# A change to a kernel

A Trainium2 kernel in Tile for eight cores. Each change is traced through the code before it is run; then its result is given, and at the end why.

## The inputs

From the reference program:

~~~python
D_MODEL = 1024
BATCH = 1
SEQ = 256
DEPTH = 2
HEAD_DIM = 64
N_HEADS_DIFF = 8
N_HEADS_MOBA = 8
DIFF_HALF = HEAD_DIM // 2
MOBA_BLOCK = 256
MOBA_TOPK = 3
MOBA_Q_CHUNK = 64
ATTN_Q_BLOCK = 128
GMLP_CHUNK = 128
GMLP_GROUPS = 8
GMLP_WIDTH = 512
CONV_CH = 512
CONV_KERNEL = 31
D_FF = -(-8 * D_MODEL // (3 * 256)) * 256
ROPE_THETA = 10000.0
EPS = 1e-6
N_EVEN = (DEPTH + 1) // 2
N_ODD = DEPTH // 2
EVEN_IN = 3 * N_HEADS_DIFF * HEAD_DIM + 3 * N_HEADS_MOBA * HEAD_DIM
EVEN_OUT = (N_HEADS_DIFF + N_HEADS_MOBA) * HEAD_DIM
ODD_IN = 2 * GMLP_WIDTH + 2 * CONV_CH
ODD_OUT = GMLP_WIDTH + CONV_CH
kernel_name = "hybrid_diffattn_moba_gmlp_conformer_block"
_first_inputs = setup_float32
_narrow_inputs = setup_float32
~~~

## The kernel

This version passes the check below. Parts that the changes do not touch are left out, as marked.

~~~python
import math
import numpy as np
import ml_dtypes
import concourse.bass as bass
from concourse import mybir
BF = mybir.dt.bfloat16
F16 = mybir.dt.float16
F32 = mybir.dt.float32
AF = mybir.ActivationFunctionType
ALU = mybir.AluOpType
AX = mybir.AxisListType
G8 = [list(range(8))]
EPS = 1e-6
# ... lines 14 to 16 left out
    A = ("core_a", "core_b", "hbm")
# ... lines 18 to 27 left out
        "conv_ln_g": (None, A),
        "conv_ln_b": (None, A),
    }
def _rope(dim):
    inv = 1.0 / (10000.0 ** (np.arange(0, dim, 2, dtype=np.float32) / np.float32(dim)))
    ang = np.arange(256, dtype=np.float32)[:, None] * inv[None, :].astype(np.float32)
    return np.cos(ang).astype(np.float32), np.sin(ang).astype(np.float32)
# ... lines 35 to 42 stand in the diff
    ET = mybir.EngineType
    with tc.sbuf_pool(name="sb", bufs=1) as sb, tc.psum_pool(name="ps", bufs=1) as ps:
        cnt = [0]
        def T(shape, dt, name):
            cnt[0] += 1
            return sb.tile(shape, dt, name=f"{name}_{cnt[0]}")
        def B(h, bank, dt=F32):
            cnt[0] += 1
            n = 512 if dt == F32 else 1024
            return ps.tile([128, n], dt, name=f"p{bank}{h}_{cnt[0]}", tag=f"{bank}{h}", bufs=1)
        last = {}
        def MM(out, lhsT, rhs, start, stop):
            last["pe"] = PE.matmul(out, lhsT, rhs, start=start, stop=stop)
        def TR(out, in_, ident):
            last["pe"] = PE.transpose(out, in_, ident)
        x_in = ins["x"][0]
        xr = [T([128, 1024], BF, f"xr{h}") for h in range(2)]
# ... lines 60 to 67 stand in the diff
        mneg, mnegT = mneg2[:, 128:256], mnegT2[:, 128:256]
        lamv = T([128, 4, 32], BF, "lamv")
        xres = T([128, 2, 128], BF, "xres")
        wo = [T([128, 8, 128], BF, f"wo{l}") for l in range(2)]
        sg = T([64, 1], BF, "sg")
        gown = T([128, 3], BF, "gown")
        fi = [T([128, 8, 2, 352], BF, f"fi{l}") for l in range(2)]
# ... lines 75 to 81 left out
        idn = np.eye(128, dtype=np.float32)
        c16 = np.zeros((128, 704), np.float32)
        msk = np.where(np.arange(128)[None, :] <= np.arange(128)[:, None], 0.0, NEG)
        c16[:, 128:256] = msk
        c16[:, 384:512] = msk.T
        c16[:, 512:640] = np.triu(np.ones((128, 128)))
        c16[:, 640:704] = np.tile(np.eye(64), (2, 1))
# ... lines 89 to 94 stand in the diff
            if depth and len(thr) >= depth:
                tc.add_manual_dep(i.ins, thr[-depth].ins.name, SYNC, reason="bounded loads in flight")
            if gate is not None:
                tc.add_manual_dep(i.ins, gate.ins.name, SYNC, reason="load placed beside arithmetic")
            thr.append(i)
        def load_start():
            A.dma_start(out=xr[0][:], in_=x_in[0:128, :])
            pid = SP.partition_id()
# ... lines 103 to 123 stand in the diff
        def load_xres(pid):
            load(xres[:], x_in.rearrange("(h p) c -> p h c", p=128)[:, :, bass.ds(pid * 128, 128)])
        def load_sg():
            load(sg[:], ins["diff_subln_g"][0].rearrange("(p o) -> p o", o=1))
        def load_wo(l, nm, **kw):
            for j in range(2):
                load(wo[l][64 * j:64 * j + 64], ins[nm][0, 512 * j:512 * j + 512].rearrange("(r p) c -> p r c", p=64), **kw)
        def load_gown(pid, **kw):
            load(gown[:, 0:2], ins["ffn_norm_g"].rearrange("l p -> p l")[bass.ds(pid * 128, 128), :], **kw)
            load(gown[:, 2:3], ins["attn_norm_g"][1].rearrange("(p o) -> p o", o=1)[bass.ds(pid * 128, 128), :], **kw)
        def load_fi(l, gu, k0, n, pid, **kw):
            src = ins["ffn_w_in"][l].rearrange("(k p) c -> p k c", p=128)
            load(fi[l][:, k0:k0 + n, gu, :], src[:, k0:k0 + n, bass.ds(pid * 352 + 2816 * gu, 352)], **kw)
        def load_fo(l, j, **kw):
            n = (128, 128, 96)[j]
            load(fo[l][0:n, j, :], ins["ffn_w_out"][l, 128 * j:128 * j + n, :], **kw)
        def load_ow(j, pid, **kw):
# ... lines 141 to 146 stand in the diff
            load(bsv[:], ins["gmlp_b_s"][0, 0].rearrange("(p o) -> p o", o=1))
            load(ob[:], ins["odd_b_in"].rearrange("o (g c) -> o g c", g=4)[0:1, :, bass.ds(pid * 64, 64)].partition_broadcast(128))
            for j, nm in enumerate(("gmlp_ln_g", "gmlp_ln_b", "conv_ln_g", "conv_ln_b", "conv_b")):
                load(lnp[:, j, :], ins[nm][0:1, :].partition_broadcast(128))
        epsc = T([128, 1], F32, "eps")
        epsr = T([128, 1], F32, "epsr")
        eps2 = T([128, 2], F32, "eps2")
        nhalf = T([128, 2], F32, "nhalf")
        ones = T([128, 128], BF, "ones")
        wz = T([128, 512], BF, "wz")
# ... lines 157 to 168 stand in the diff
        def setup0():
            for m in (1.0, 4.0):
                V.memset(eps8[m][:], m * EPS / 8)
            V.memset(wz[:], 0.0)
            V.memset(epsc[:], EPS)
            V.memset(epsr[:], EPS ** 0.5)
            V.memset(eps2[:, 0:1], 4 * EPS)
            V.memset(eps2[:, 1:2], EPS)
            V.memset(nhalf[:], -0.5)
# ... lines 178 to 212 stand in the diff
            ls = T([128, 2], F32, "ls")
            PL.tensor_mul(lt[:], lamv[:, 0:4:2, :], lamv[:, 1:4:2, :])
            for j in range(2):
                A.activation(lj[:, j, :], lt[:, j, :], AF.Copy, accum_out=ls[:, j:j + 1])
            le = st[0]["le"] = T([128, 2], F32, "le")
            A.activation(le[:], ls[:], AF.Exp)
        def lam_setup2():
            le = st[0]["le"]
            PL.tensor_sub(nlam[:], le[:, 1:2], le[:, 0:1])
            PL.tensor_scalar_add(nlam[:], nlam[:], -(0.8 - 0.6 * math.exp(0.0)))
        sgc = T([128, 1], F32, "sgc")
        def small_setup():
            PL.memset(sgc[64:128], 1.0)
            PL.tensor_scalar_mul(sgc[0:64], sg[:], 1.0 - (0.8 - 0.6 * math.exp(0.0)))
            PL.tensor_copy(gownf[:], gown[:])
            PL.tensor_copy(cf[:], idb)
        def warm(h, bank, n, cols=512):
            w = B(h, bank)
            for _ in range(n):
                MM(w[:, 0:cols], wz[:, 0:128], wz[:, 0:cols], True, True)
        class Half:
            def __init__(self, rc, n):
                self.rc, self.n = rc, n
            def __getitem__(self, _):
                return self.rc[:, self.n]
        class Cols:
            def __init__(self, al, n):
                self.al, self.n = al, n
            def __getitem__(self, _):
                return self.al[:, :, self.n, :]
        box = {}
        for h in range(2):
            for nm in ("ao", "hxa", "rc0", "hxb", "do", "hxc", "rc1", "al"):
                if nm == "rc1":
                    rc = T([128, 2, 8, 64], BF, f"{nm}{h}")
                    for n in range(2):
                        box[f"{nm}{h}{n}"] = Half(rc, n)
                elif nm == "al":
                    al = T([128, 8, 2, 64], BF, f"{nm}{h}")
                    for n in range(2):
                        box[f"{nm}{h}{n}"] = Cols(al, n)
                else:
                    box[f"{nm}{h}"] = T([128, 8, 128], BF, f"{nm}{h}")
            for nm in ("ssa", "ssb", "ssc"):
                box[f"{nm}{h}"] = T([128, 8, 1], F32, f"{nm}{h}")
# ... lines 258 to 266 left out
        AGP = "R p f -> S p R f"
        st = [{}, {}]
        def transpose_x(h):
            s = st[h]
            s["hT"] = T([128, 8, 128], F16, f"hT{h}")
            s["pa"], s["pb"] = B(h, "a", BF), B(h, "b", BF)
            for k in range(8):
                TR((s["pa"], s["pb"])[k // 4][:, 128 * (k % 4):128 * (k % 4) + 128], xr[h][:, 128 * k:128 * k + 128], idb)
        def evac_x(h, j):
            s = st[h]
            p = (s["pa"], s["pb"])[j][:, 0:512].rearrange("p (k s) -> p k s", k=4)
            V.tensor_mul(s["hT"][:, 4 * j:4 * j + 4, :], p, gaf[:, 4 * j:4 * j + 4].unsqueeze(2).to_broadcast([128, 4, 128]))
        def xstat(h):
            s = st[h]
            junk = T([128, 1024], BF, "junk")
            ss = T([128, 2], F32, "ss")
            A.activation(junk[:], xr[h][:], AF.Square, accum_out=ss[:, 0:1])
# ... lines 284 to 298 stand in the diff
            for k in range(8):
                MM(pv[:, 0:128], s["hT"][:, k, :], wi[:, k, 4:6, :], k == 0, k == 7)
# ... lines 301 to 387 stand in the diff
                MM(s["S"][0][:, 0:512], idb, bm(mneg2, 2), True, False)
                MM(s["S"][1][:, 0:256], idb, mneg2, True, False)
# ... lines 390 to 414 stand in the diff
            s["dg"] = T([128, 3, 128], BF, "dg")
            if h == 0:
                V.tensor_reduce(nm[:], s["S"][0][:, 0:384].rearrange("p (m k) -> p m k", m=3), axis=AX.X, op=ALU.max, negate=True)
            else:
                V.tensor_reduce(nm[:, 0:2], s["S"][0][:].rearrange("p (m k) -> p m k", m=2), axis=AX.X, op=ALU.max, negate=True)
        def smax2(h):
            s = st[h]
            nm, dg = s["nm"], s["dg"]
            if h == 0:
                A.activation(dg[:, 2, :], idb, AF.Copy, scale=nm[:, 2:3])
                for m in range(2):
                    V.tensor_scalar_mul(dg[:, m, :], idb, nm[:, m:m + 1])
            else:
                A.activation(dg[:, 1, :], idb, AF.Copy, scale=nm[:, 1:2])
                V.tensor_scalar_mul(dg[:, 0, :], idb, nm[:, 0:1])
                V.tensor_reduce(nm[:, 2:3], s["S"][1][:, 0:256], axis=AX.X, op=ALU.max, negate=True)
                V.tensor_scalar_mul(dg[:, 2, :], idb, nm[:, 2:3])
        def expo(h):
            s = st[h]
            if h == 0:
                s["P"] = T([128, 3, 128], BF, "P0")
                MM(s["E"][0][:, 0:384], ones[:], s["dg"][:].rearrange("p m q -> p (m q)"), False, True)
                A.activation(s["P"][:].rearrange("p m q -> p (m q)"), s["E"][0][:, 0:384], AF.Exp)
            else:
                s["P"] = [T([128, 2, 2, 128], BF, "P1"), T([128, 2, 128], BF, "P2")]
                for b in range(2):
                    MM(s["E"][0][:, 256 * b:256 * b + 256], ones[:], s["dg"][:, 0:2, :].rearrange("p m q -> p (m q)"), False, b == 1)
                for b in range(2):
                    MM(s["E"][1][:, 128 * b:128 * b + 128], ones[:], s["dg"][:, 2, :], False, b == 1)
                A.activation(s["P"][0][:].rearrange("p b m q -> p (b m q)"), s["E"][0][:], AF.Exp)
# ... lines 445 to 451 stand in the diff
                        w = s["P"][:, m, :]
                    else:
                        w = s["P"][0][:, b, m, :] if m < 2 else s["P"][1][:, b, :]
                    MM(po[:, 65 * m:65 * m + 65], w, vt[b][:, m // 2, :], b == 0, b == h)
        def post_a(h):
            s = st[h]
            po = s["po"][:, 0:195].rearrange("p (m d) -> p m d", m=3)
            l1, l2, l3 = (po[:, m, 64:65] for m in range(3))
# ... lines 460 to 467 left out
            s["l"] = (po, l2, l3, ll, rl, zj)
            V.tensor_mul(c[:], l1, nlam[:])
            V.tensor_scalar_mul(ll[:], epsr[:], l1)
            V.tensor_scalar_mul(a1[:], po[:, 0, 0:64], l2)
            V.tensor_scalar(out=ll[:], in0=ll[:], scalar1=l2, scalar2=None, op0=ALU.mult)
            V.scalar_tensor_tensor(out=z[:], in0=po[:, 1, 0:64], scalar=c[:], in1=a1[:], op0=ALU.mult, op1=ALU.add)
        def post_a2(h):
            s = st[h]
            po, l2, l3, ll, rl, zj = s["l"]
            z, es = s["z"], s["es"]
            V.tensor_mul(es[:, 3:4], ll[:], ll[:])
            V.scalar_tensor_tensor(out=zj[:], in0=z[:], scalar=1.0, in1=z[:], op0=ALU.mult, op1=ALU.mult, accum_out=es[:, 0:1])
            V.reciprocal(rl[:], l3)
            A.activation(es[:, 1:2], es[:, 0:1], AF.Ln, scale=1.0 / 64, bias=es[:, 3:4])
            A.activation(es[:, 2:3], es[:, 1:2], AF.Exp, scale=-0.5)
            A.activation(s["o"][:, 64:128], po[:, 2, 0:64], AF.Copy, scale=rl[:])
        def post_b(h):
# ... lines 485 to 487 left out
        def send_o(h, bank):
            s = st[h]
            pt = B(h, bank, BF)
            TR(pt[:, 0:128], s["o"][:], idb)
            s["poT"] = pt
        def send_o2(h, stream):
# ... lines 494 to 496 left out
            if stream == "ao" and h:
                V.tensor_scalar_mul(oT[:], pt[:, 0:128], sgc[:])
            elif stream == "ao":
                A.activation(oT[:], pt[:, 0:128], AF.Copy, scale=sgc[:])
            else:
                V.tensor_copy(oT[:], pt[:, 0:128])
            s["ao"] = gather(f"{stream}{h}", oT[:], AGP)
        def publish_a(h, key, gcol):
# ... lines 505 to 509 left out
        def publish_s(h, key):
# ... lines 511 to 513 left out
            A.activation(s["sqx"][:], px[:, 0:128], AF.Square)
        def publish_x(h, key):
# ... lines 516 to 518 left out
            A.activation(s["xT"][:], px[:, 0:128], AF.Copy)
        def publish_b(h, key):
            s = st[h]
            pss = B(h, "b")
            MM(pss[:, 0:1], s["sqx"][:], ones[:, 0:1], True, True)
            sv = T([128, 1], F32, "sv")
            V.tensor_copy(sv[:], pss[:, 0:1])
            s["ssx"] = gather(f"ss{key}{h}", sv[:], AGP)
        def publish_add(h, key, gcol):
# ... lines 528 to 535 left out
            A.activation(s["sqx"][:], s["xT"][:], AF.Square)
        def rnorm(h, mul):
# ... lines 538 to 540 left out
            V.scalar_tensor_tensor(out=vj[:], in0=s["ssx"][:].rearrange("p r o -> p (r o)"), scalar=mul / 1024,
                                   in1=eps8[mul][:], op0=ALU.mult, op1=ALU.add, accum_out=v[:])
            s["r"] = T([128, 1], F32, "rr")
            PL.tensor_tensor(out=s["r"][:], in0=v[:], in1=nhalf[:, 0:1], op=ALU.pow)
        def out_proj(h, l, res=True):
            s = st[h]
            px = s["px"] = B(h, "a")
            if l == 0:
                MM(px[:, 0:128], xres[:, h, :], idb, True, False)
            elif res:
                MM(px[:, 0:128], cf[:], s["xT"][:], True, False)
            for r in range(8):
                MM(px[:, 0:128], wo[l][:, r, :], s["ao"][:, r, :], not res and r == 0, r == 7)
        FC = ((0, 128), (128, 128), (256, 96))
        def ffn_g(h, l, j):
            s = st[h]
            if j == 0:
                s["pg"] = [B(h, b) for b in ("abc", "cba")[h]]
                s["t1"] = [T([128, n], BF, "t1") for _, n in FC]
            c0, n = FC[j]
            for k in range(8):
                MM(s["pg"][j][:, 0:n], s["hx"][:, k, :], fi[l][:, k, 0, c0:c0 + n], k == 0, k == 7)
        def ffn_r(h):
            s = st[h]
            s["dr"] = T([128, 128], BF, "dr")
            V.tensor_scalar(out=s["dr"][:], in0=idb, scalar1=s["r"][:], scalar2=s["r"][:], op0=ALU.mult, op1=ALU.mult)
        def ffn_gl(h, j):
# ... lines 568 to 570 left out
            A.activation(th[:], s["pg"][j][:, 0:n], AF.Tanh, scale=s["r"][:])
            V.scalar_tensor_tensor(out=s["t1"][j][:], in0=th[:], scalar=1.0, in1=s["pg"][j][:, 0:n], op0=ALU.add, op1=ALU.mult)
        def ffn_t(h, p):
            s = st[h]
            if p == 0:
                s["pt"] = [B(h, "ac"[h]), B(h, "b")]
                for j in range(2):
                    MM(s["pt"][0][:, 128 * j:128 * j + 128], s["t1"][j][:], s["dr"][:], True, True)
            else:
                MM(s["pt"][1][0:96, 0:128], s["t1"][2][:], s["dr"][:], True, True)
        def ffn_t2(h, p):
            s = st[h]
            if p == 0:
                s["tT"] = [T([128, 256], F32, "tT"), T([128, 128], F32, "tTb")]
                A.activation(s["tT"][0][:], s["pt"][0][:, 0:256], AF.Copy)
            else:
                A.activation(s["tT"][1][0:96], s["pt"][1][0:96, 0:128], AF.Copy)
# ... lines 588 to 619 left out
                V.tensor_copy(y, s["py"][0][:])
# ... lines 621 to 665 left out
        def odd_setup_dw():
            cwt = st[0]["cwt"]
            PL.tensor_mul(dw[:], i2.unsqueeze(1).to_broadcast([128, 16, 64]), cwt[:].unsqueeze(2).to_broadcast([128, 16, 64]))
        def odd_setup_b():
            pr = B(1, "d")
            MM(pr[:, 0:1], wmT[:], ones[:, 0:1], True, True)
            rs = T([128, 1], F32, "rsm")
            V.tensor_scalar_mul(rs[:], pr[:, 0:1], 0.5)
            bsf = T([128, 1], F32, "bsf")
            V.tensor_scalar_mul(bsf[:], bsv[:], 0.5)
            V.tensor_scalar(out=Bt[:], in0=lnp[:, 1, :], scalar1=rs[:], scalar2=bsf[:], op0=ALU.mult, op1=ALU.add)
        def odd_setup_c():
            PL.tensor_scalar_mul(g0h[:], lnp[:, 0, :], 0.5)
            PL.tensor_scalar_mul(lnh[:], lnp[:, 2:4, :], 0.5)
            PL.tensor_scalar_mul(cb2[:], lnp[:, 4, :], 2.0)
        def odd_proj(h, k0=0, k1=8):
            s = st[h]
            if k0 == 0:
                s["pp"] = B(h, "a")
            pp = s["pp"]
            for k in range(k0, k1):
                MM(pp[:, 0:256], s["hx"][:, k, :], ow[:, k, :, :], k == 0, k == 7)
        def odd_p(h):
            s = st[h]
            pp, r = s["pp"], s["r"]
            p = s["p"] = [T([128, 128], F32, "podd") for _ in range(2)]
            obf = ob[:].rearrange("p g c -> p (g c)")
            V.scalar_tensor_tensor(out=p[1][:], in0=pp[:, 128:256], scalar=r[:], in1=obf[:, 128:256], op0=ALU.mult, op1=ALU.add)
            t2 = T([128, 64], F32, "t2")
            A.activation(t2[:], p[1][:, 64:128], AF.Tanh, scale=0.5)
            s["t2"] = t2
        def odd_pb(h):
            s = st[h]
            obf = ob[:].rearrange("p g c -> p (g c)")
            V.scalar_tensor_tensor(out=s["p"][0][:], in0=s["pp"][:, 0:128], scalar=s["r"][:], in1=obf[:, 0:128], op0=ALU.mult, op1=ALU.add)
        def odd_p2(h):
# ... lines 702 to 704 left out
            V.scalar_tensor_tensor(out=c2[:], in0=t2[:].unsqueeze(1).to_broadcast([128, 2, 64]), scalar=1.0,
                                   in1=p[1][:, 0:64].unsqueeze(1).to_broadcast([128, 2, 64]), op0=ALU.add, op1=ALU.mult)
        def odd_p3(h):
# ... lines 708 to 710 left out
            A.activation(ga_[:], p[0][:], AF.Square, scale=math.sqrt(0.044715))
            s["ga"] = ga_
        def odd_p4(h):
# ... lines 714 to 716 left out
            V.scalar_tensor_tensor(out=gb_[:], in0=ga_[:], scalar=1.0, in1=p[0][:], op0=ALU.add, op1=ALU.mult)
            s["gb"] = gb_
        def odd_gt(h):
            s = st[h]
            s["gt"] = T([128, 128], F32, "get")
            A.activation(s["gt"][:], s["gb"][:], AF.Tanh, scale=math.sqrt(2.0 / math.pi))
        def odd_ct(h):
            s = st[h]
            pl, pu = B(h, "b", BF), B(h, "c", BF)
            TR(pl[:, 0:128], s["c2"][:].rearrange("p a b -> p (a b)"), idb)
            TR(pu[:, 0:128], s["c2"][:].rearrange("p a b -> p (a b)"), idb)
            t0 = 128 * h
            V.tensor_copy(cbuf[0:64, 30 + t0:158 + t0], pl[0:64, 0:128])
            A.activation(cbuf[64:128, 14 + t0:142 + t0], pu[64:128, 0:128], AF.Copy)
        def odd_gel(h):
# ... lines 732 to 734 left out
            V.scalar_tensor_tensor(out=gl[:], in0=s["gt"][:], scalar=1.0, in1=s["p"][0][:], op0=ALU.add, op1=ALU.mult)
# ... lines 736 to 739 left out
            PL.tensor_mul(s["uG"][:], gl[:, 0:64], g0h[:])
            PL.tensor_mul(s["uB"][:], gl[:, 0:64], Bt[:])
        def odd_conv(h):
            s = st[h]
            t0 = 128 * h
            pc = s["pc"] = B(h, "d")
            for k in range(16):
                MM(pc[:, 0:64], cbuf[:, t0 + k:t0 + k + 128], dw[:, k, :], k == 0, k == 15)
        def odd_cv(h):
# ... lines 749 to 752 left out
            s["rb"] = gather(f"bs{h}", s["bs"][:], "R p g f -> S p g R f")
        def odd_stat(h):
            s = st[h]
            s["mv"] = T([128, 2, 2], F32, "mv")
            for g in range(2):
                V.bn_aggr(out=s["mv"][:, g, :], in_=s["rb"][:, g].rearrange("p a b -> p (a b)"))
            s["rs"] = T([128, 2], F32, "rs")
            ve = T([128, 2], F32, "ve")
            V.tensor_scalar_add(ve[:], s["mv"][:, :, 1], 4 * EPS)
            s["ve"] = ve
            s["yg"] = T([128, 64], F32, "yg")
            V.scalar_tensor_tensor(out=s["yg"][:], in0=s["cv"][:], scalar=s["mv"][:, 1, 0:1], in1=lnh[:, 0, :], op0=ALU.subtract, op1=ALU.mult)
        def odd_sp(h):
            s = st[h]
            PL.tensor_tensor(out=s["rs"][:], in0=s["ve"][:], in1=nhalf[:], op=ALU.pow)
        def odd_fin(h):
            s = st[h]
            z = T([128, 64], BF, "z")
            V.tensor_scalar(out=z[:], in0=s["gl"][:, 64:128], scalar1=s["mv"][:, 0, 0:1], scalar2=s["rs"][:, 0:1], op0=ALU.subtract, op1=ALU.mult)
            s["z1"] = z
        def odd_fin1(h):
# ... lines 774 to 777 left out
            V.scalar_tensor_tensor(out=y[:], in0=s["yg"][:], scalar=s["rs"][:, 1:2], in1=lnh[:, 1, :], op0=ALU.mult, op1=ALU.add)
# ... lines 779 to 781 left out
        def odd_pz(h):
            s = st[h]
            s["pz"] = B(h, "b")
            MM(s["pz"][:, 0:64], wmT[:], s["z1"][:], True, True)
        def odd_fin2(h):
# ... lines 787 to 792 left out
            V.scalar_tensor_tensor(out=o[:, 64:128], in0=yt[:], scalar=1.0, in1=y[:], op0=ALU.add, op1=ALU.mult)
            V.tensor_add(o[:, 0:64], cg[:], s["uB"][:])
        steps = []
        def at(t, fn, *a, **kw):
            steps.append((t, len(steps), lambda: fn(*a, **kw)))
        def both(ts, fn, *a, **kw):
            for h in range(2):
                if ts[h] is not None:
                    at(ts[h], fn, h, *a, **kw)
        env = {}
        def begin():
            env["pid"] = load_start()
            setup0()
        def gains():
# ... lines 807 to 812 stand in the diff
            for gu in range(2):
                for k in range(0, 8, 4):
                    load_fi(0, gu, k, 4, pid)
# ... lines 816 to 827 stand in the diff
                load_wo(1, "odd_w_out", gate=gate)
            elif n == 2:
                for k in range(0, 8, 2):
                    load_fi(1, 0, k, 2, pid, gate=gate)
            elif n == 3:
                for k in range(0, 8, 2):
                    load_fi(1, 1, k, 2, pid, gate=gate)
            else:
                for j in ((0, 2), (1,))[n - 4]:
                    load_fo(1, j, gate=gate)
# ... lines 838 to 936 stand in the diff
                at(u + (0.09, -0.125 if l else -0.195)[h], rnorm, h, 4.0)
                at(u + 0.100, ffn_g, h, l, 0)
                at(u + 0.110, ffn_r, h)
                at(u + 0.125, ffn_gl, h, 0)
                at(u + 0.130, ffn_g, h, l, 1)
                at(u + 0.140, ffn_gl, h, 1)
# ... lines 943 to 961 left out
        at(30.210, out_proj, 1, 0)
        at(30.235, publish_a, 1, "a", 0)
        at(30.262, publish_s, 1, "a")
        at(30.720, publish_x, 1, "a")
        at(30.655, publish_b, 1, "a")
        at(30.656, burst, 1)
        at(30.66, odd_setup_a)
        at(31.136, burst, 2)
# ... lines 970 to 972 left out
        at(31.705, publish_b, 0, "b")
        at(31.707, burst, 3)
# ... lines 975 to 995 left out
        nx(publish_a, 1, "b", 2)
        nx(publish_s, 1, "b")
        nx(odd_stat, 0)
        nx(publish_x, 1, "b")
        nx(odd_sp, 0)
        nx(publish_b, 1, "b")
        nx(burst, 4)
# ... lines 1003 to 1010 left out
        nx(burst, 5)
        nx(odd_p, 1)
        nx(send_o, 0, "c")
        nx(send_o2, 0, "do")
# ... lines 1015 to 1023 left out
        nx(out_proj, 0, 1)
        w(2, 0, "c")
        nx(publish_a, 0, "c", 1)
        nx(publish_s, 0, "c")
        nx(odd_stat, 1)
        nx(publish_x, 0, "c")
        nx(publish_b, 0, "c")
# ... lines 1031 to 1036 left out
        at(50.155, send_o, 1, "c")
        at(50.156, send_o2, 1, "do")
        ffn(50.0, 1)
        at(50.360, out_proj, 1, 1, False)
        at(50.560, publish_add, 1, "c", 1)
        at(50.710, publish_b, 1, "c")
        at(59.0, sum_last, 0)
        at(60.0, sum_last, 1)
        with tc.manual_schedule(engines={ET.PE, ET.Activation, ET.DVE, ET.Pool, ET.SP}):
            with tc.collective(replica_groups=G8, shared_outs=[t[:] for t in box.values()], sems=len(box), stream="all") as cc:
                col["cc"] = cc
                for _, _, fn in sorted(steps, key=lambda s: (s[0], s[1])):
                    fn()
~~~

## The check

Each version is built for the chip and then run in the instruction-level simulator with its race detector on. The run must end, and the outputs must be finite and agree with the reference within bounds. A version can fail by a data race, a semaphore race, a deadlock, NaN or inf, wrong values, a read of memory that it has not written, or a refusal by the build. The simulator fills memory that was never written with NaN and refuses most reads of bytes that still belong to an earlier tile. Tile gives a tile its slot at its first write; tiles of one tag take their slots in the order in which the code first writes them, while other ready work may be reordered; a deadlock over slots is found when the kernel is built. The race detector takes semaphore waits and drains, with what follows from them, as order. Queue order serves between TensorE's matmuls and transposes, except in the row-tile case below; on another engine it does not order a compute instruction's write after an earlier compute instruction's read, whatever the distance. It also counts as data races, when nothing orders them, two engines on one PSUM bank and 32-partition quadrant, reads included; two matmuls from different row tiles of one tiling mode into one bank and quadrant; and two Pool instructions in which different Q7 cores both read or both write the same 16 partitions, the cores being counted from each operand's start partition. A wait on an engine's compute instruction covers its earlier compute instructions. Most reads of SBUF or PSUM bytes last written under another tensor's name are refused, padding included.

## Change 1, to the kernel above

~~~diff
--- before.py
+++ after.py
@@ -35,8 +35,16 @@
 def _tables():
     c32, s32 = _rope(32)
     c64, s64 = _rope(64)
-    t = np.concatenate([c32, -s32, s32, c64, -s64, s64], 1)
-    return np.ascontiguousarray(t.reshape(2, 128, 144).transpose(1, 0, 2).reshape(128, 288).astype(np.float32))
+    t = [np.concatenate([x32, x32, x32, x32, x64, x64], 1).T for x32, x64 in ((c32, c64), (s32, s64))]
+    t = np.stack(t, 1).reshape(128, 2, 2, 128)
+    return np.ascontiguousarray(t.transpose(0, 2, 1, 3).reshape(128, 512).astype(np.float32))
+def _rotate():
+    p = np.zeros((128, 128), np.float32)
+    for o, w in ((0, 16), (32, 16), (64, 32)):
+        for j in range(w):
+            p[o + w + j, o + j] = -1.0
+            p[o + j, o + w + j] = 1.0
+    return p.astype(np.float16)
 def kernel(tc, ins, outs):
     nc = tc.nc
     V, A, PE, PL, SP = nc.vector, nc.scalar, nc.tensor, nc.gpsimd, nc.sync
@@ -60,8 +68,9 @@
         idt = T([128, 128], BF, "idt")
         idb = idt[:]
         wi = T([128, 8, 6, 64], BF, "wi")
-        gn = T([128, 192], BF, "gn")
-        tab = [T([128, 144], F32, f"tab{h}") for h in range(2)]
+        gr = T([2, 128], BF, "gr")
+        tab = [T([128, 2, 128], F32, f"tab{h}") for h in range(2)]
+        rot = T([128, 128], F16, "rot")
         ga8 = T([8, 128], BF, "ga8")
         cst = T([128, 704], BF, "cst")
         mneg2, mnegT2, triu, i2 = cst[:, 0:256], cst[:, 256:512], cst[:, 512:640], cst[:, 640:704]
@@ -89,6 +98,7 @@
         id_d = nc.inline_tensor(idn.astype(ml_dtypes.bfloat16), name="cid")
         cb_d = nc.inline_tensor(c16.astype(ml_dtypes.bfloat16), name="cbf")
         tab_d = nc.inline_tensor(_tables(), name="ctab")
+        rot_d = nc.inline_tensor(_rotate(), name="crot")
         thr = []
         def load(out, in_, depth=0, gate=None):
             i = SP.dma_start(out=out, in_=in_)
@@ -103,21 +113,23 @@
             A.dma_start(out=idt[:], in_=id_d[:])
             A.dma_start(out=ga8[:], in_=ins["attn_norm_g"][0].rearrange("(k p) -> k p", p=128))
             wsrc = ins["even_w_in"][0].rearrange("(k p) (g c) -> p k g c", p=128, g=6)
-            segs = [0, 3, 1, 4, 2, 5]
+            segs = [1, 4, 0, 3, 2, 5]
             ld = lambda j: load(wi[:, :, j, :], wsrc[:, :, segs[j], bass.ds(pid * 64, 64)])
             ld(0)
-            for o, w, nm in ((0, 32, "diff_q_norm_g"), (32, 32, "diff_k_norm_g"), (64, 64, "moba_q_norm_g"), (128, 64, "moba_k_norm_g")):
-                PL.dma_start(out=gn[:, o:o + w], in_=ins[nm][0:1, :].partition_broadcast(128))
+            for i, c in enumerate("kq"):
+                A.dma_start(out=gr[i:i + 1, 0:64].rearrange("o (m d) -> o m d", m=2),
+                            in_=ins[f"diff_{c}_norm_g"][0:1, :].unsqueeze(1).to_broadcast([1, 2, 32]))
+                A.dma_start(out=gr[i:i + 1, 64:128], in_=ins[f"moba_{c}_norm_g"][0:1, :])
             A.preload_act_table_set("natural_log_exp_and_others")
-            ld(1)
+            for j in range(1, 4):
+                ld(j)
+            load(tab[0][:], tab_d[:, 0:256].rearrange("p (i s) -> p i s", i=2))
+            load(rot[:], rot_d[:])
+            load(cst[:, 0:512], cb_d[:, 0:512])
             load(xr[1][:], x_in[128:256, :])
-            load(tab[0][:], tab_d[:, 0:144])
-            ld(2)
-            ld(3)
-            load(tab[1][:], tab_d[:, 144:288])
             ld(4)
             ld(5)
-            load(cst[:], cb_d[:])
+            load(tab[1][:], tab_d[:, 256:512].rearrange("p (i s) -> p i s", i=2))
             for j, nm in enumerate(("diff_lambda_q1", "diff_lambda_k1", "diff_lambda_q2", "diff_lambda_k2")):
                 load(lamv[:, j, :], ins[nm][0:1, :].partition_broadcast(128))
             return pid
@@ -141,6 +153,7 @@
             osrc = ins["odd_w_in"][0].rearrange("(k p) (g c) -> p k g c", p=128, g=4)
             load(ow[:, :, j, :], osrc[:, :, j, bass.ds(pid * 64, 64)], **kw)
         def load_odd_small(pid):
+            load(cst[:, 512:704], cb_d[:, 512:704])
             load(cw[0:16, 0:64], ins["conv_w"][0, 0:16, :])
             load(cw[0:15, 64:128], ins["conv_w"][0, 16:31, :])
             load(ws[:], ins["gmlp_w_s"][0, 0])
@@ -157,12 +170,13 @@
         gaf = T([128, 8], F32, "gaf")
         idh = T([128, 128], F16, "idh")
         cf = T([128, 128], F32, "cf")
-        qz = [T([128, 3, 128], F16, f"qz{h}") for h in range(2)]
-        kT = T([128, 256], F16, "kT")
+        KQ = T([128, 4, 128], F16, "KQ")
+        Bo = T([128, 128], BF, "Bo")
+        Lc = T([128, 128], BF, "Lc")
+        scl = T([128, 1], F32, "scl")
+        gkq = T([128, 2], F32, "gkq")
         vt = [T([128, 2, 65], BF, f"v{h}") for h in range(2)]
         cbuf = T([128, 290], BF, "cbuf")
-        gs = T([128, 192], BF, "gs")
-        CS = [[[T([128, 2, 64], F32, f"CS{h}{i}{k}") for k in range(2)] for i in range(2)] for h in range(2)]
         nlam = T([128, 1], F32, "nlam")
         gownf = T([128, 3], F32, "gownf")
         eps8 = {m: T([128, 8], F32, "eps8") for m in (1.0, 4.0)}
@@ -178,35 +192,15 @@
             V.memset(cw[:], 0.0)
             V.memset(cbuf[:], 0.0)
             V.memset(ones[:], 1.0)
+            V.memset(Bo[:], 0.0)
+            for o, w in ((0, 32), (32, 32), (64, 64)):
+                V.memset(Bo[o:o + w, o:o + w], 1.0)
+            V.memset(Lc[:, 0:64], 32.0)
+            V.memset(Lc[:, 64:128], 64.0)
+            V.memset(scl[0:64], 32 ** -0.5)
+            V.memset(scl[64:128], 1.0 / 8)
             for h in range(2):
                 V.memset(vt[h][:, :, 64:65], 1.0)
-                V.memset(qz[h][:], 0.0)
-        def setup_gs(kind):
-            w, o = ((32, 0), (64, 64))[kind]
-            v = lambda t: t[:, o:o + 2 * w].rearrange("p (q f j) -> p q f j", q=2, f=2)
-            for f in range(2):
-                PL.tensor_copy(v(gs)[:, :, f, :], v(gn)[:, :, 1 - f, :])
-        def setup_cs(h, i, kind, eng):
-            t = tab[h]
-            g = (gn, gs)[i]
-            c = CS[h][i][kind]
-            if kind == 0:
-                for q in range(2):
-                    o = c[:, q, :].rearrange("p (m f j) -> p m f j", m=2, f=2)
-                    g0 = g[:, 32 * q:32 * q + 32].rearrange("p (m f j) -> p m f j", m=1, f=2).to_broadcast([128, 2, 2, 16])
-                    if i == 0:
-                        t0 = t[:, 0:16].rearrange("p (m f j) -> p m f j", m=1, f=1).to_broadcast([128, 2, 2, 16])
-                    else:
-                        t0 = t[:, 16:48].rearrange("p (m f j) -> p m f j", m=1, f=2).to_broadcast([128, 2, 2, 16])
-                    eng.tensor_mul(o, g0, t0)
-            else:
-                o = c[:].rearrange("p q (f j) -> p q f j", f=2)
-                g0 = g[:, 64:192].rearrange("p (q f j) -> p q f j", q=2, f=2)
-                if i == 0:
-                    t0 = t[:, 48:80].rearrange("p (q f j) -> p q f j", q=1, f=1).to_broadcast([128, 2, 2, 32])
-                else:
-                    t0 = t[:, 80:144].rearrange("p (q f j) -> p q f j", q=1, f=2).to_broadcast([128, 2, 2, 32])
-                eng.tensor_mul(o, g0, t0)
         def lam_setup():
             lt = T([128, 2, 32], F32, "lt")
             lj = T([128, 2, 32], F32, "lj")
@@ -284,15 +278,16 @@
             A.activation(ss[:, 1:2], ss[:, 0:1], AF.Ln, scale=1.0 / 1024, bias=epsc[:])
             s["rx"] = T([128, 1], F32, "rx")
             A.activation(s["rx"][:], ss[:, 1:2], AF.Exp, scale=-0.5)
-            s["e2"] = T([128, 2], F32, "e2")
-            for j, f in enumerate((32 ** 0.5, 8.0)):
-                PL.tensor_scalar(out=s["e2"][:, j:j + 1], in0=ss[:, 0:1], scalar1=f * EPS / 1024, scalar2=f * EPS * EPS, op0=ALU.mult, op1=ALU.add)
-        def qkv(h):
-            s = st[h]
-            pq = s["pq"] = B(h, "c")
-            for q in range(2):
-                for k in range(8):
-                    MM(pq[:, 128 * q:128 * q + 128], s["hT"][:, k, :], wi[:, k, 2 * q:2 * q + 2, :], k == 0, k == 7)
+            e = T([128, 1], F32, "e2")
+            PL.tensor_scalar(out=e[:], in0=ss[:, 0:1], scalar1=EPS / 1024, scalar2=EPS * EPS, op0=ALU.mult, op1=ALU.add)
+            s["De"] = T([128, 128], BF, "De")
+            PL.tensor_scalar_mul(s["De"][:], idb, e[:])
+        def qk(h, i):
+            s = st[h]
+            p = B(h, "ca"[i])
+            s["pkq"] = [*s.get("pkq", ()), p]
+            for k in range(8):
+                MM(p[:, 0:128], wi[:, k, 2 * i:2 * i + 2, :].rearrange("p j c -> p (j c)"), s["hT"][:, k, :], k == 0, k == 7)
         def vproj(h):
             s = st[h]
             pv = s["pv"] = B(h, "d")
@@ -301,87 +296,51 @@
         def vevac(h):
             s = st[h]
             A.activation(vt[h][:, :, 0:64], s["pv"][:, 0:128].rearrange("p (m d) -> p m d", m=2), AF.Copy, scale=s["rx"][:])
-        kd = lambda z, kind: z.rearrange("p (q c) -> p q c", q=2)[:, :, 64 * kind:64 * kind + 64]
-        dv = lambda z, hf: z.rearrange("p q (m d) -> p q m d", m=2)[:, :, :, 16 * hf:16 * hf + 16]
-        mv = lambda z, hf: z[:, :, 32 * hf:32 * hf + 32]
-        def rope_a(h):
-            s = st[h]
-            pq = s["pq"]
-            s["sq"] = T([128, 256], F32, "sq")
-            s["rb"] = [T([128, 2, 64], F32, f"rb{k}") for k in range(2)]
-            A.activation(s["sq"][:], pq[:, 0:256], AF.Square)
-        def rope_a2(h):
-            s = st[h]
-            s["pqs"] = T([128, 256], F32, "pqs")
-            if h == 0:
-                s["pqs"] = [T([128, 2, 64], F32, "pqs")]
-                A.activation(s["pqs"][0][:], kd(s["pq"][:, 0:256], 0), AF.Copy)
-            else:
-                t = T([128, 256], F32, "pqs")
-                A.activation(t[:], s["pq"][:, 0:256], AF.Copy)
-                s["pqs"] = [kd(t[:], 0), kd(t[:], 1)]
-        def rope_ra(h):
-            s = st[h]
-            s["ra"] = [T([128, 2, 64], F32, f"ra{k}") for k in range(2)]
-            for k in range(2):
-                V.tensor_mul(s["ra"][k][:], kd(s["pq"][:, 0:256], k), CS[h][0][k][:])
-        def rope_b(h):
-            s = st[h]
-            s6 = s["s6"] = T([128, 2, 3], F32, "s6")
-            sq2 = s["sq"][:].rearrange("p (q c) -> p q c", q=2)
-            V.reduce_sum(s6[:, :, 0:2], sq2[:, :, 0:64].rearrange("p q (m d) -> p q m d", m=2), axis=AX.X)
-            V.reduce_sum(s6[:, :, 2:3], sq2[:, :, 64:128].unsqueeze(2), axis=AX.X)
-        def rope_c(h):
-            s = st[h]
-            pq, s6 = s["pq"], s["s6"]
-            l6 = T([128, 2, 3], F32, "l6")
-            A.activation(l6[:, :, 0:2], s6[:, :, 0:2], AF.Ln, scale=32 ** -0.5, bias=s["e2"][:, 0:1])
-            A.activation(l6[:, :, 2:3], s6[:, :, 2:3], AF.Ln, scale=1.0 / 8, bias=s["e2"][:, 1:2])
-            s["r6"] = T([128, 2, 3], F32, "r6")
+        def rope_sq(h, i):
+            s = st[h]
+            p = s["pkq"][i]
+            if i == 0:
+                s["sq"] = [T([128, 128], BF, "sq") for _ in range(2)]
+            A.activation(s["sq"][i][:], p[:, 0:128], AF.Square)
+        def rope_ab(h, i):
+            s = st[h]
+            p = s["pkq"][i]
+            if i == 0:
+                s["ab"] = [[T([128, 128], F16, "rab") for _ in range(2)] for _ in range(2)]
+            for j in range(2):
+                V.scalar_tensor_tensor(out=s["ab"][i][j][:], in0=p[:, 0:128], scalar=gkq[:, i:i + 1], in1=tab[h][:, j, :],
+                                       op0=ALU.mult, op1=ALU.mult)
+        def rope_e(h):
+            s = st[h]
+            s["pss"] = B(h, "b")
+            MM(s["pss"][:, 0:256], Lc[:], bm(s["De"][:], 2), True, False)
+        def rope_ss(h, i):
+            s = st[h]
+            MM(s["pss"][:, 128 * i:128 * i + 128], Bo[:], s["sq"][i][:], False, i == 1)
+        def rope_rot(h):
+            s = st[h]
+            s["pr"] = B(h, "c")
+            for i in range(2):
+                o = s["pr"][:, 128 * i:128 * i + 128]
+                MM(o, idh[:], s["ab"][i][0][:], True, False)
+                MM(o, rot[:], s["ab"][i][1][:], False, True)
+        def rope_r(h):
+            s = st[h]
+            l6 = T([128, 256], F32, "l6")
+            A.activation(l6[:], s["pss"][:, 0:256], AF.Ln, scale=scl[:])
+            s["r6"] = T([128, 256], F32, "r6")
             A.activation(s["r6"][:], l6[:], AF.Exp, scale=-0.5)
-        def rope_rb(h):
-            s = st[h]
-            for hf in range(2):
-                PL.tensor_mul(dv(s["rb"][0][:], hf), dv(s["pqs"][0][:], 1 - hf), dv(CS[h][1][0][:], hf))
-            if h == 1:
-                for hf in range(2):
-                    PL.tensor_mul(mv(s["rb"][1][:], hf), mv(s["pqs"][1][:], 1 - hf), mv(CS[h][1][1][:], hf))
-        def rope_rbm(h):
-            s = st[h]
-            for hf in range(2):
-                V.tensor_mul(mv(s["rb"][1][:], hf), mv(kd(s["pq"][:, 0:256], 1), 1 - hf), mv(CS[h][1][1][:], hf))
-        def rope_add(h, k):
-            s = st[h]
-            (V, PL)[h].tensor_add(s["ra"][k][:], s["ra"][k][:], s["rb"][k][:])
         def rope_d(h):
             s = st[h]
-            r6 = s["r6"]
-            s["qk"] = T([128, 256], F16, "qk")
-            qk = s["qk"][:]
-            V.tensor_mul(kd(qk, 0).rearrange("p q (m d) -> p q m d", m=2),
-                         s["ra"][0][:].rearrange("p q (m d) -> p q m d", m=2),
-                         r6[:, :, 0:2].unsqueeze(3).to_broadcast([128, 2, 2, 32]))
-            V.tensor_mul(kd(qk, 1), s["ra"][1][:], r6[:, :, 2:3].to_broadcast([128, 2, 64]))
-        def tq(h):
-            s = st[h]
-            pk, pq = B(h, "a", F16), B(h, "b", F16)
-            TR(pq[:, 0:128], s["qk"][:, 0:128], idh[:])
-            TR(pk[:, 0:128], s["qk"][:, 128:256], idh[:])
-            TR(pk[:, 128:256], s["qk"][:, 0:128], idh[:])
-            s["pqT"], s["pkT"] = pq, pk
-        def tq2(h):
-            s = st[h]
-            pq, pk = s["pqT"], s["pkT"]
-            V.tensor_copy(qz[h][0:32, 0, :], pq[0:32, 0:128])
-            A.activation(kT[:, 128 * h:128 * h + 128], pk[:, 0:128], AF.Copy)
-            V.tensor_copy(qz[h][32:64, 1, :], pq[32:64, 0:128])
-            A.activation(qz[h][64:128, 2, :], pk[64:128, 128:256], AF.Copy)
+            V.tensor_mul(KQ[:, h:4:2, :], s["pr"][:, 0:256].rearrange("p (i s) -> p i s", i=2),
+                         s["r6"][:].rearrange("p (i s) -> p i s", i=2))
+        MR = ((0, 32), (32, 64), (64, 128))
         def bm(t, n):
             return t.unsqueeze(1).to_broadcast([128, n, t.shape[1]])
         def smask(h):
             s = st[h]
             if h == 0:
-                s["S"] = [B(0, "c")]
+                s["S"] = [B(0, "a")]
                 MM(s["S"][0][:, 0:384], idb, bm(mneg, 3), True, False)
             else:
                 s["S"] = [B(1, "c"), B(1, "d")]
@@ -390,25 +349,27 @@
         def scores(h):
             s = st[h]
             if h == 0:
-                for m in range(3):
-                    MM(s["S"][0][:, 128 * m:128 * m + 128], qz[0][:, m, :], kT[:, 0:128], False, m == 2)
+                for m, (a, b) in enumerate(MR):
+                    MM(s["S"][0][:, 128 * m:128 * m + 128], KQ[a:b, 2, :], KQ[a:b, 0, :], False, m == 2)
             else:
-                for m in range(3):
-                    MM(s["S"][m // 2][:, 256 * (m % 2):256 * (m % 2) + 256], qz[1][:, m, :], kT[:], False, m > 0)
+                for m, (a, b) in enumerate(MR):
+                    MM(s["S"][m // 2][:, 256 * (m % 2):256 * (m % 2) + 256], KQ[a:b, 3, :], KQ[a:b, 0:2, :].rearrange("p h s -> p (h s)"), False, m > 0)
         def scoresT(h):
             s = st[h]
             if h == 0:
-                s["E"] = [B(0, "a")]
+                s["E"] = [B(0, "b")]
                 MM(s["E"][0][:, 0:384], idb, bm(mnegT, 3), True, False)
-                MM(s["E"][0][:, 0:384], kT[:, 0:128], qz[0][:].rearrange("p m q -> p (m q)"), False, False)
+                for m, (a, b) in enumerate(MR):
+                    MM(s["E"][0][:, 128 * m:128 * m + 128], KQ[a:b, 0, :], KQ[a:b, 2, :], False, False)
             else:
                 s["E"] = [B(1, "a"), B(1, "b")]
                 mt = mnegT2.rearrange("p (b q) -> p b q", b=2).unsqueeze(2)
                 MM(s["E"][0][:, 0:512], idb, mt.to_broadcast([128, 2, 2, 128]), True, False)
                 MM(s["E"][1][:, 0:256], idb, mnegT2, True, False)
-                for b in range(2):
-                    MM(s["E"][0][:, 256 * b:256 * b + 256], kT[:, 128 * b:128 * b + 128], qz[1][:, 0:2, :].rearrange("p m q -> p (m q)"), False, False)
-                    MM(s["E"][1][:, 128 * b:128 * b + 128], kT[:, 128 * b:128 * b + 128], qz[1][:, 2, :], False, False)
+                for m, (x, y) in enumerate(MR):
+                    for b in range(2):
+                        o = s["E"][m // 2][:, 256 * b + 128 * m:256 * b + 128 * m + 128] if m < 2 else s["E"][1][:, 128 * b:128 * b + 128]
+                        MM(o, KQ[x:y, b, :], KQ[x:y, 3, :], False, False)
         def smax(h):
             s = st[h]
             nm = s["nm"] = T([128, 3], F32, "nm")
@@ -445,7 +406,7 @@
                 A.activation(s["P"][1][:].rearrange("p b q -> p (b q)"), s["E"][1][:, 0:256], AF.Exp)
         def pvm(h):
             s = st[h]
-            po = s["po"] = B(h, "b" if h == 0 else "c")
+            po = s["po"] = B(h, "c")
             for m in range(3):
                 for b in range(h + 1):
                     if h == 0:
@@ -807,6 +768,11 @@
             pg = B(1, "d", BF)
             TR(pg[:, 0:8], ga8[:], idb[0:8, 0:8])
             V.tensor_copy(gaf[:], pg[:, 0:8])
+        def gains_kq():
+            pg = B(1, "d", BF)
+            TR(pg[:, 0:2], gr[:], idb[0:2, 0:2])
+            V.tensor_copy(gkq[:], pg[:, 0:2])
+            V.tensor_copy(idh[:], idb)
         def loads1():
             pid = env["pid"]
             load_wo(0, "even_w_out")
@@ -816,12 +782,14 @@
                     if gu == 0:
                         (load_sg() if k else load_xres(pid))
             load_gown(pid)
-            for j in range(3):
-                load_fo(0, j)
-            load_odd_small(pid)
         def burst(n):
             pid, gate = env["pid"], last["pe"]
-            if n == 0:
+            if n == 6:
+                for j in range(2):
+                    load_fo(0, j, gate=gate)
+            elif n == 0:
+                load_fo(0, 2, gate=gate)
+                load_odd_small(pid)
                 for j in (3, 2, 0, 1):
                     load_ow(j, pid, gate=gate)
             elif n == 1:
@@ -838,99 +806,88 @@
         W = lambda t, n, h=0, bank="d": at(t, warm, h, bank, n)
         at(8.7, begin)
         W(8.8, 6)
-        at(11.8, transpose_x, 0)
-        at(11.9, gains)
-        W(12.7, 3)
-        at(12.0, xstat, 0)
-        at(13.1, evac_x, 0, 0)
-        at(13.7, evac_x, 0, 1)
-        at(13.8, loads1)
-        at(14.0, setup_gs, 0)
-        at(14.1, transpose_x, 1)
-        at(14.2, xstat, 1)
-        at(14.3, evac_x, 1, 0)
-        at(14.4, evac_x, 1, 1)
-        W(14.5, 2)
-        at(14.15, setup_cs, 0, 1, 0, PL)
-        at(14.18, setup_gs, 1)
-        at(14.19, setup_cs, 0, 1, 1, PL)
-        at(15.0, lambda: V.tensor_copy(idh[:], idb))
-        at(15.1, qkv, 0)
-        at(15.8, setup_cs, 0, 0, 0, V)
-        at(15.81, setup_cs, 0, 0, 1, V)
-        at(16.0, setup_cs, 1, 1, 0, PL)
-        at(16.01, setup_cs, 1, 1, 1, PL)
-        at(16.5, qkv, 1)
-        at(16.65, rope_a, 0)
-        at(16.7, rope_ra, 0)
-        at(16.9, rope_a2, 0)
-        at(17.0, rope_b, 0)
-        at(17.2, rope_rb, 0)
-        at(17.4, rope_a, 1)
-        at(17.45, rope_rbm, 0)
-        W(17.5, 1)
-        at(17.6, rope_c, 0)
-        at(17.75, lam_setup)
-        at(15.82, setup_cs, 1, 0, 0, V)
-        at(15.83, setup_cs, 1, 0, 1, V)
-        at(17.8, rope_add, 0, 1)
-        at(17.9, rope_add, 0, 0)
-        at(18.1, vproj, 0)
-        at(17.7, rope_a2, 1)
-        at(18.2, rope_d, 0)
-        at(18.25, vproj, 1)
-        at(18.3, smask, 0)
-        at(18.4, vevac, 0)
-        at(18.45, rope_rb, 1)
-        at(18.5, tq, 0)
-        at(18.55, rope_b, 1)
-        at(18.8, tq2, 0)
-        at(18.85, rope_ra, 1)
-        at(18.9, vevac, 1)
-        at(19.0, rope_c, 1)
-        at(19.5, scores, 0)
-        at(19.6, scoresT, 0)
-        at(19.7, smax, 0)
-        at(19.75, smax2, 0)
-        at(19.9, lam_setup2)
-        at(19.95, small_setup)
-        W(20.0, 2)
-        at(19.1, rope_add, 1, 0)
-        at(19.15, rope_add, 1, 1)
-        at(20.4, rope_d, 1)
-        at(20.7, expo, 0)
-        at(21.85, tq, 1)
-        at(20.75, smask, 1)
-        at(21.86, tq2, 1)
-        at(21.8, pvm, 0)
-        at(21.9, scores, 1)
-        at(22.0, post_a, 0)
-        at(22.3, scoresT, 1)
-        at(22.5, post_a2, 0)
-        W(22.6, 1)
-        W(23.9, 1, 0, "b")
-        at(22.9, post_b, 0)
-        at(22.7, smax, 1)
-        at(23.3, smax2, 1)
-        at(23.8, send_o, 0, "d")
-        at(24.0, send_o2, 0, "ao")
-        at(24.1, expo, 1)
-        W(24.5, 2)
-        at(25.0, pvm, 1)
-        W(25.1, 1)
-        at(25.15, out_proj, 0, 0)
-        at(25.25, publish_a, 0, "a", 0)
-        W(25.16, 3, 0, "b")
-        at(27.07, burst, 0)
-        at(25.2, post_a, 1)
-        at(25.26, publish_s, 0, "a")
-        at(25.3, post_a2, 1)
-        at(25.265, publish_x, 0, "a")
-        at(25.31, publish_b, 0, "a")
-        at(25.5, post_b, 1)
-        at(26.56, send_o, 1, "c")
-        at(26.7, send_o2, 1, "ao")
-        at(27.8, lambda: A.preload_act_table_set("exp_and_others"))
+        at(11.70, gains)
+        at(11.75, transpose_x, 0)
+        at(11.8, xstat, 0)
+        at(12.5, evac_x, 0, 0)
+        at(13.1, evac_x, 0, 1)
+        at(13.2, loads1)
+        W(12.9, 2)
+        at(13.3, gains_kq)
+        at(13.8, qk, 0, 0)
+        at(13.9, rope_e, 0)
+        W(14.0, 1)
+        at(14.4, rope_sq, 0, 0)
+        at(14.5, rope_ab, 0, 0)
+        at(14.7, qk, 0, 1)
+        at(14.8, rope_ss, 0, 0)
+        W(14.9, 1)
+        at(15.2, rope_sq, 0, 1)
+        at(15.3, rope_ab, 0, 1)
+        at(15.4, rope_ss, 0, 1)
+        at(15.5, rope_r, 0)
+        at(15.6, rope_rot, 0)
+        at(15.7, smask, 0)
+        W(15.8, 2)
+        at(16.5, transpose_x, 1)
+        at(16.51, xstat, 1)
+        at(16.6, rope_d, 0)
+        at(16.7, evac_x, 1, 0)
+        at(17.1, scores, 0)
+        at(17.2, scoresT, 0)
+        at(17.4, smax, 0)
+        at(17.5, smax2, 0)
+        at(17.55, lam_setup)
+        at(17.6, evac_x, 1, 1)
+        at(17.62, vproj, 0)
+        W(17.65, 1)
+        at(17.7, vevac, 0)
+        at(18.3, expo, 0)
+        at(18.4, lam_setup2)
+        at(18.41, small_setup)
+        at(18.9, qk, 1, 0)
+        at(18.91, rope_e, 1)
+        at(18.93, rope_sq, 1, 0)
+        at(19.0, pvm, 0)
+        at(19.05, qk, 1, 1)
+        at(19.1, vproj, 1)
+        at(19.2, rope_ab, 1, 0)
+        at(19.3, post_a, 0)
+        at(19.35, rope_ss, 1, 0)
+        at(19.4, rope_sq, 1, 1)
+        at(19.45, rope_ss, 1, 1)
+        at(19.5, post_a2, 0)
+        at(19.6, rope_ab, 1, 1)
+        at(19.7, rope_r, 1)
+        at(19.8, rope_rot, 1)
+        at(19.85, smask, 1)
+        at(20.0, post_b, 0)
+        at(20.1, send_o, 0, "d")
+        at(20.2, send_o2, 0, "ao")
+        at(20.25, vevac, 1)
+        at(20.3, rope_d, 1)
+        at(20.4, scores, 1)
+        at(20.5, scoresT, 1)
+        at(20.6, smax, 1)
+        at(20.7, smax2, 1)
+        at(20.8, burst, 6)
+        at(20.9, expo, 1)
+        at(21.0, pvm, 1)
+        at(21.1, post_a, 1)
+        at(21.2, post_a2, 1)
+        W(21.3, 1)
+        at(21.4, out_proj, 0, 0)
+        at(21.45, burst, 0)
+        W(21.5, 2, 0, "b")
+        at(21.6, publish_a, 0, "a", 0)
+        at(21.7, publish_s, 0, "a")
+        at(21.8, publish_x, 0, "a")
+        at(21.9, publish_b, 0, "a")
+        at(22.0, post_b, 1)
+        W(22.1, 2, 0, "b")
+        at(22.2, send_o, 1, "c")
+        at(22.3, send_o2, 1, "ao")
+        at(22.4, lambda: A.preload_act_table_set("exp_and_others"))
         def ffn(t, l):
             for h in range(2):
                 u = t + h
~~~

### Trace

1. Hunks, in the diff's order.
 - `_tables` now gives [128, 512] cos/sin with channels on partitions. `_rotate` gives a [128, 128] signed permutation.
 - `gr` [2, 128], `tab` [128, 2, 128] and `rot` replace `gn` and the old `tab`.
 - `rot_d` is added. The load order changes, `segs` becomes [1, 4, 0, 3, 2, 5], and `cst[:, 512:704]` moves to `load_odd_small`.
 - `KQ`, `Bo`, `Lc`, `scl` and `gkq` replace `qz`, `kT`, `gs` and `CS`. Memsets are added and `setup_gs`/`setup_cs` go.
 - `xstat` builds `De`. `qk` writes banks c and a. The rope helpers use b (`pss`) and c (`pr`).
 - `smask(0)` moves to bank a, `scoresT(0)` to b and `pvm` to c. Scores take partition slices of `KQ`.
 - `gains_kq` uses bank d of half 1. Burst 6 is added. The step times are rewritten.

2. Tables. `c32` is [256, 16] and `c64` is [256, 32], so four of the first and two of the second give 128 columns. Transposed, this is [128, 256] for cos and for sin. The stack is [128, 2, 256], reshaped to [128, 2, 2, 128] as (channel, i, half, s). Transpose (0, 2, 1, 3) puts half ahead of i, so `tab_d[:, 0:256]` is half 0 with i outer, as `load(tab[0]...)` reads it. Closed.

3. Rotation. With out = lhsT.T @ rhs, `p[o+w+j, o+j] = -1` gives out[o+j] = -b[o+w+j], and the other entry gives out[o+w+j] = b[o+j]. With b = x·g·sin and the same angle in both halves, this is the rotary form. Closed.

4. Norm. `MM(pss, Lc, De)` gives 32·e or 64·e per row by output partition, and `Bo` adds the sum of squares of the channel's group. `scl` is 32^-0.5 or 1/8. The old form was 32^-0.5·ss + 32^0.5·e, and 32^-0.5·32 = 32^0.5; 64/8 = 8 agrees with the old 8.0. In the bank, `rope_e` has start=True over 256 columns and the `rope_ss` calls accumulate. Closed.

5. Channel order. `segs` [1, 4, 0, 3] makes weights j=0,1 k and j=2,3 q; `gr` rows are loaded in "kq" order. `KQ[:, h:4:2, :]` stores k at index h and q at index h+2. `scores(0)` reads indices 2 and 0, `scores(1)` reads 3 and 0:2. Closed.

6. Are the new bytes written before their reads? `Bo`, `Lc` and `scl` are fully memset in `setup0`. `gr` is filled by four DMAs, two per row. `gkq` and `idh` are written at 13.3, before `rope_ab` at 14.5. `cst[:, 512:704]` is loaded at 21.45, and `odd_setup_a` runs at 30.66. `fo[0]` comes at 20.8 and 21.45, before the FFN. Closed.

7. Row tiles. `MR = ((0, 32), (32, 64), (64, 128))`, and `scores(0)` issues `MM(s["S"][0][:, 128 * m:...], KQ[a:b, 2, :], KQ[a:b, 0, :], ...)`. For m=0 the operands start at partition 0 with K=32; for m=1 they start at 32 with K=32. These are two 32-row tiles of one mode. Both write all 128 output partitions of one bank, at columns 0:128 and 128:256, back to back. The old code ran full 128-row contractions against zero-filled `qz`. The Trainium skill's page "PSUM — Partial Sum Buffer" says that different row tiles may not access one bank at once and that software must order them. Tile gives two TensorE instructions only queue order, which does not serve here. Result: a data race in `scores(0)`, and again in `scoresT` and `scores(1)`, if the run gets that far.

8. Bank slots of half 0, each tag having `bufs=1`.
 - c: `qk(0,0)` is last read at 14.5; `pr` is written at 15.6 and read at 16.6; `pvm` writes at 19.0.
 - a: `qk(0,1)` is last read at 15.3; `smask(0)` writes at 15.7.
 - b: `pss` is read at 15.5; `scoresT` writes at 17.2.
 - d: `vproj(0)` at 17.62, then `W(17.65, 1)`, then the reader `vevac(0)` at 17.7. The warm tile must wait for an ACT instruction that is listed later. What stands before `vevac(0)` on ACT, such as `xstat(1)` and `lam_setup`, needs no TensorE work later than 17.65. The wait ends, so no cycle arises.

9. Bank slots of half 1.
 - a: `pa` is read at 16.7; `qk(1,1)` writes at 19.05 and is read at 19.6; `scoresT(1)` writes at 20.5.
 - b: `pb` is read at 17.6; `pss` is written at 18.91 and read at 19.7; `scoresT(1)` follows.
 - c: `qk(1,0)`, then `pr` at 19.8, then `smask(1)` at 19.85, while `rope_d(1)` reads `pr` at 20.3 on VectorE.
 - d: `pv` from `vproj(1)` at 19.1, then `S[1] = B(1, "d")` first written by `smask(1)` at 19.85, while the reader `vevac(1)` is at 20.25 on ACT.

10. Does the wait on c end? `rope_d(1)` needs `pr` (TensorE, 19.8) and `r6` (ACT, 19.7), both ahead of the blocked point. VectorE before it has `post_b(0)` at 20.0, whose lines are left out; its inputs belong to half 0 and come from `post_a` and `post_a2`. Nothing printed ties it to later TensorE work. The c wait alone shows no cycle.

11. Does the wait on d end? The queues around it, in the order of the step list:
 - TensorE: `MM(s["S"][1][:, 0:256], idb, mneg2, True, False)` at 19.85, then `TR(pt[:, 0:128], s["o"][:], idb)` of `send_o(0)` at 20.1.
 - ACT: `send_o2(0, "ao")` at 20.2, then `vevac(1)` at 20.25. For h=0 the first branch, `stream == "ao" and h`, is false, so `A.activation(oT[:], pt[:, 0:128], AF.Copy, scale=sgc[:])` runs on ACT.
 
 The mask matmul needs the slot of `pv`, which is free only after `vevac(1)`. `vevac(1)` stands behind the `send_o2(0)` activation, which reads the output of TR. TR stands behind the mask matmul. The cycle is mask MM → `vevac(1)` → `send_o2(0)` → TR → mask MM.

12. Can anything break the cycle? The tag has one buffer, so there is no second slot for `S[1]`. The steps run under `tc.manual_schedule` with PE and Activation among its engines, and they are sorted by time, so each of these engines takes the code's order. Moving TR ahead of the ready-blocked mask matmul, or `vevac(1)` ahead of `send_o2(0)`, would avoid it. The old list had `vevac(1)` at 18.9 and `smask(1)` at 20.75, the reverse order, so no such wait existed. Left open: whether a manually ordered engine may still be reordered.

13. Remaining places. The `Bo` memset at partition 32 spans 32 partitions and is legal. `TR(pg[:, 0:2], gr[:], idb[0:2, 0:2])` takes two rows from partition 0 into bank d of half 1, after the `gains` tile there has been read. `De` is built on Pool from SBUF operands only. No fault was found in these.

14. Two faults stand. The cycle over bank d of half 1 holds in the listed queue order, and slot deadlocks are found when the kernel is built, before any simulation. The row-tile race of step 7 would be met only in the run, and becomes the first failure if the engines were reordered around the cycle. The forecast is a deadlock.

Verdict before the run: it deadlocks (chance of passing: 4 in 100).

### Result

The version deadlocked.

~~~text
concourse.bass_interp.DeadlockException: Deadlock detected!
Tile pd1_148_474 (needed by I-476, InstMatmult from kernel.py::63) is waiting for a slot of tag 'd1' of pool 'ps' (bufs=1); all of that tag's slots are held by pd1_131_425.
If the tiles on a line above must be live at the same time, raise bufs= for their tag or give some of them another tag.
Core 0, ins I-479, InstMatmult from kernel.py::65 deadlocked waiting for instruction I-476, InstMatmult from kernel.py::63 to start in instruction I-479
Core 0, ins I-481, InstActivation from kernel.py::461 deadlocked waiting for instruction I-479, InstMatmult from kernel.py::65 to complete in instruction I-481
Core 0, ins I-482, InstRemoteDMABroadcastHostgenTriggerAnt from kernel.py::258 deadlocked waiting for instruction I-481, InstActivation from kernel.py::461 to complete in instruction I-482
Core 0, ins I-483, InstRemoteWaitInc from kernel.py::259 deadlocked waiting for instruction I-482, InstRemoteDMABroadcastHostgenTriggerAnt from kernel.py::258 to complete in instruction I-483
Core 0, ins I-484, InstActivation from kernel.py::298 deadlocked waiting for instruction I-481, InstActivation from kernel.py::461 to start in instruction I-484
Core 0, ins I-486, InstMatmult from kernel.py::63 deadlocked waiting for instruction I-479, InstMatmult from kernel.py::65 to start in instruction I-486
Core 0, ins I-487, InstMatmult from kernel.py::63 deadlocked waiting for instruction I-486, InstMatmult from kernel.py::63 to start in instruction I-487
Core 0, ins I-488, InstMatmult from kernel.py::63 deadlocked waiting for instruction I-487, InstMatmult from kernel.py::63 to start in instruction I-488
Core 0, ins I-491, InstMatmult from kernel.py::63 deadlocked waiting for instructio
~~~

## Trying a fix

Step 11 found it: `I-476` is the mask matmul needing `pd1_148_474`, `pd1_131_425` is `pv`, `I-479` the transpose, `I-481` `send_o2(0)`, `I-484` `vevac(1)`. The message is cut. `smask(1)` must follow `vevac(1)` and `rope_d(1)`; step 7's row tiles need full contractions.

~~~diff
--- before.py
+++ after.py
@@ -171,5 +171,6 @@
         idh = T([128, 128], F16, "idh")
         cf = T([128, 128], F32, "cf")
-        KQ = T([128, 4, 128], F16, "KQ")
+        KQ = T([128, 2, 128], F16, "KQ")
+        qz = [T([128, 3, 128], F16, f"qz{h}") for h in range(2)]
         Bo = T([128, 128], BF, "Bo")
         Lc = T([128, 128], BF, "Lc")
@@ -202,4 +203,5 @@
             for h in range(2):
                 V.memset(vt[h][:, :, 64:65], 1.0)
+                V.memset(qz[h][:], 0.0)
         def lam_setup():
             lt = T([128, 2, 32], F32, "lt")
@@ -333,6 +335,7 @@
         def rope_d(h):
             s = st[h]
-            V.tensor_mul(KQ[:, h:4:2, :], s["pr"][:, 0:256].rearrange("p (i s) -> p i s", i=2),
-                         s["r6"][:].rearrange("p (i s) -> p i s", i=2))
+            V.tensor_mul(KQ[:, h, :], s["pr"][:, 0:128], s["r6"][:, 0:128])
+            for m, (a, b) in enumerate(MR):
+                V.tensor_mul(qz[h][a:b, m, :], s["pr"][a:b, 128:256], s["r6"][a:b, 128:256])
         MR = ((0, 32), (32, 64), (64, 128))
         def bm(t, n):
@@ -350,9 +353,9 @@
             s = st[h]
             if h == 0:
-                for m, (a, b) in enumerate(MR):
-                    MM(s["S"][0][:, 128 * m:128 * m + 128], KQ[a:b, 2, :], KQ[a:b, 0, :], False, m == 2)
+                for m in range(3):
+                    MM(s["S"][0][:, 128 * m:128 * m + 128], qz[0][:, m, :], KQ[:, 0, :], False, m == 2)
             else:
-                for m, (a, b) in enumerate(MR):
-                    MM(s["S"][m // 2][:, 256 * (m % 2):256 * (m % 2) + 256], KQ[a:b, 3, :], KQ[a:b, 0:2, :].rearrange("p h s -> p (h s)"), False, m > 0)
+                for m in range(3):
+                    MM(s["S"][m // 2][:, 256 * (m % 2):256 * (m % 2) + 256], qz[1][:, m, :], KQ[:].rearrange("p h s -> p (h s)"), False, m > 0)
         def scoresT(h):
             s = st[h]
@@ -360,6 +363,5 @@
                 s["E"] = [B(0, "b")]
                 MM(s["E"][0][:, 0:384], idb, bm(mnegT, 3), True, False)
-                for m, (a, b) in enumerate(MR):
-                    MM(s["E"][0][:, 128 * m:128 * m + 128], KQ[a:b, 0, :], KQ[a:b, 2, :], False, False)
+                MM(s["E"][0][:, 0:384], KQ[:, 0, :], qz[0][:].rearrange("p m q -> p (m q)"), False, False)
             else:
                 s["E"] = [B(1, "a"), B(1, "b")]
@@ -367,8 +369,7 @@
                 MM(s["E"][0][:, 0:512], idb, mt.to_broadcast([128, 2, 2, 128]), True, False)
                 MM(s["E"][1][:, 0:256], idb, mnegT2, True, False)
-                for m, (x, y) in enumerate(MR):
-                    for b in range(2):
-                        o = s["E"][m // 2][:, 256 * b + 128 * m:256 * b + 128 * m + 128] if m < 2 else s["E"][1][:, 128 * b:128 * b + 128]
-                        MM(o, KQ[x:y, b, :], KQ[x:y, 3, :], False, False)
+                for b in range(2):
+                    MM(s["E"][0][:, 256 * b:256 * b + 256], KQ[:, b, :], qz[1][:, 0:2, :].rearrange("p m q -> p (m q)"), False, False)
+                    MM(s["E"][1][:, 128 * b:128 * b + 128], KQ[:, b, :], qz[1][:, 2, :], False, False)
         def smax(h):
             s = st[h]
@@ -861,5 +862,5 @@
         at(19.7, rope_r, 1)
         at(19.8, rope_rot, 1)
-        at(19.85, smask, 1)
+        at(20.35, smask, 1)
         at(20.0, post_b, 0)
         at(20.1, send_o, 0, "d")
~~~

At 20.35 the mask matmuls follow both readers of their slots and the transpose of `send_o(0)`, so the wait closes no cycle. Zeroed `qz` gives every score matmul 128 rows, which removes the row tiles; products with zero leave the sums unchanged. It adds 1536 bytes per partition, less 512 from `KQ`, where `CS` freed 4096. The risk is a fault in the new rope or in left-out lines that the deadlock hid, since no values have been checked. Chance of passing: 77 in 100.

The patched version passed the check.

The pass confirms the repair of the ring, and values within bounds with the new rope and full-row scores; the patched version was not run on a chip. The patch cures the fault. "`smask(1)` must follow `vevac(1)` and `rope_d(1)`" overstates: only `vevac(1)` closed the ring, as step 10 shows for bank c. "step 7's row tiles need full contractions" overstates too: a bank for each row tile, or a semaphore wait between row tiles that share one, would also keep them apart. It gives up the mask fill listed ahead of `send_o(0)` and the partition-sliced score operands. No run tested the row-tile hunks alone.

## Why change 1 failed

The deciding rule is in the message: tag `d1` has one slot, and each queue's instruction waits for the start of the one before it. A slot is therefore freed only if its last reader stands ahead of whatever waits on TensorE work behind the new tile's first write. Before the change, `vevac(1)` at 18.9 preceded `smask(1)` at 20.75, so the slot was free in time.

On a chip. The build stops while the instructions are being ordered, so no program exists and nothing reaches a chip.

The trace in hindsight. The forecast was right. Step 11 decided it, with all four members of the ring; the message shows the same links, except that `vevac(1)` is what frees the slot, which comes from the code. It settles the doubt left open in step 12 ("whether a manually ordered engine may still be reordered"): the TensorE and ACT queues are held in list order.

Step 8's "no TensorE work later than 17.65" is borne out as far as the build got, since the printed message names only tag `d1`. Step 10 leaned on `post_b`, whose lines are left out. The patched version lists `smask(1)` after `rope_d(1)`, so its pass does not test that step. The message bears it out: `smask(1)` issues its bank c matmul first, and the instruction that waits for a slot is the later one, into bank d, so the slot of bank c had been freed by then.

The row-tile race of step 7 was not run, because the build stopped first. Its matmuls contract `KQ[0:32]` and `KQ[32:64]` into one bank; the patched version does not have it, using full 128-row `qz[h][:, m, :]` against `KQ`.

To carry over. When steps of a manually ordered kernel are retimed and a PSUM tag has one buffer, check for each tile that the last reader of the previous tile stands, in its own engine's queue, ahead of anything that waits on TensorE work listed after the new tile's first write, and that the reader's own inputs, through whatever queues they come, need no such work either.
